# A change to a kernel

A Trainium2 kernel in Tile. Each change is traced through the code before it is run; then its result is given, and at the end why.

## The inputs

From the reference program:

~~~python
D_MODEL = 1024
BATCH = 1
SEQ = 512
DEPTH = 1
H_A = 8
DQK_A = D_MODEL // 16
DV_A = D_MODEL // 8
QK_A = H_A * DQK_A
V_A = H_A * DV_A
CHUNK = 64
CONV_K = 4
H_B = 8
HD_B = D_MODEL // 8
W_B = H_B * HD_B
QBLK = 128
D_FF = 4 * D_MODEL
EPS = 1e-6
IN_SIZES = (QK_A, QK_A, V_A, V_A, H_A, H_A, W_B, W_B, W_B, D_MODEL, D_MODEL)
IN_COLS = sum(IN_SIZES)
DEPTH_2 = 2
EXPAND = 2
MIX_WIDTH = EXPAND * D_MODEL
HG_WIDTH = MIX_WIDTH // 2
HG_HEAD_DIM = 128
HG_HEADS = HG_WIDTH // HG_HEAD_DIM
HG_CHUNK = 64
ATT_WIDTH = MIX_WIDTH - HG_WIDTH
ATT_HEAD_DIM = 64
ATT_HEADS = ATT_WIDTH // ATT_HEAD_DIM
ATT_KV_HEADS = max(1, ATT_HEADS // 8)
ATT_GROUP = ATT_HEADS // ATT_KV_HEADS
KV_WIDTH = ATT_KV_HEADS * ATT_HEAD_DIM
WINDOW = 128
ATT_BLOCK = 128
ATT_SCALE = 1.0 / math.sqrt(ATT_HEAD_DIM)
ROPE_THETA = 10000.0
NORM_EPS = 1e-6
NEG_INF = -1e30
LB_FLOOR = 1e-20
SPLIT_SIZES = (HG_WIDTH, HG_WIDTH, HG_WIDTH, HG_WIDTH, ATT_WIDTH, KV_WIDTH, KV_WIDTH, ATT_WIDTH)
def setup_inputs(seed=0):
    out = dict(first_inputs(seed))
    for name, value in second_inputs(seed + 1).items():
        if name != "x":
            out[name + "_2"] = value
    return out
def setup_inputs(seed=0):
    import zlib
    import numpy as np
    out = dict(_drawn_inputs(seed))
    spreads = {}
    factors = {'b_gate': 8.0, 'sb_q_norm_g': 2.842, 'lb_param_2': 8.0, 'sinks_2': 6.536}
    for name, (base, spread) in spreads.items():
        noise = np.random.default_rng([zlib.crc32(name.encode()), seed]).standard_normal(out[name].shape)
        drawn = base * np.exp(spread * noise) if base else spread * noise
        out[name] = jnp.asarray(drawn.astype(out[name].dtype))
    for name, factor in factors.items():
        out[name] = (out[name] * factor).astype(out[name].dtype)
    return out
~~~

## The kernel

This version passes the check below. Parts that the changes do not touch are left out, as marked.

~~~python
from contextlib import ExitStack
import numpy as np
import concourse.bass as bass
import concourse.tile as tile
from concourse import mybir
F32 = mybir.dt.float32
F32R = mybir.dt.float32r
I32 = mybir.dt.int32
U8 = mybir.dt.uint8
AF = mybir.ActivationFunctionType
ALU = mybir.AluOpType
PSUM = bass.MemoryType.PSUM
DRAM = bass.MemoryType.DRAM
P = 128
S = 512
D = 1024
NT = S // P
KT = D // P
EPS = 1e-6
EVP = 10000
WL = 5
WR = 6
BIG = 1e30
C_ID, C_SB, C_SWA, C_COS, C_SIN, C_HG, C_END = 0, 128, 256, 512, 640, 896, 1536
def constants():
    c = np.zeros((P, C_END), np.float32)
    p = np.arange(P)[:, None]
    f = np.arange(P)[None, :]
    c[:, C_ID:C_ID + P] = p == f
    c[:, C_SB:C_SB + P] = np.where(f >= p, np.float32(-BIG), np.float32(0))
    c[:, C_SWA:C_SWA + P] = np.where(f > p, np.float32(0), np.float32(BIG))
    c[:, C_SWA + P:C_SWA + 2 * P] = np.where(f <= p, np.float32(0), np.float32(BIG))
    s32 = np.arange(P)[:, None] % 32
    t32 = np.arange(32)[None, :]
    j16 = np.arange(16)[None, :]
    m = [np.tile(s32 == t32, (1, 4)), np.tile(s32 == 2 * j16, (1, 4))]
    for b in (2, 4, 8):
        m.append(np.tile(((s32 // b) % 2 == 0) & (t32 // b == s32 // b + 1), (1, 4)))
    m.append(np.tile(s32 < 16, (1, 64)))
    c[:, C_HG:C_END] = np.concatenate(m, 1)
    half = 32
    inv = np.power(np.float32(10000.0), -np.arange(half, dtype=np.float32) / np.float32(half)).astype(np.float32)
    ang = np.arange(S, dtype=np.float32)[:, None] * inv[None, :]
    cos = np.cos(ang).astype(np.float32) * np.float32(-0.125)
    sin = np.sin(ang).astype(np.float32) * np.float32(-0.125)
    cc = cos.reshape(NT, P, 32)
    ss = np.concatenate([-sin, sin], 1).reshape(NT, P, 64)
    c[:, C_COS:C_COS + 128] = cc.transpose(1, 0, 2).reshape(P, 128)
    c[:, C_SIN:C_SIN + 256] = ss.transpose(1, 0, 2).reshape(P, 256)
    return c
class Kern:
    def __init__(self, tc, ctx):
        self.tc = tc
        self.nc = tc.nc
        self.ctx = ctx
        self.cp = ctx.enter_context(tc.tile_pool(name="const", bufs=1))
        self.wp = ctx.enter_context(tc.tile_pool(name="w", bufs=1))
        self.hp = ctx.enter_context(tc.tile_pool(name="h", bufs=1))
        self.sp = ctx.enter_context(tc.tile_pool(name="small", bufs=1))
        self.mm = ctx.enter_context(tc.tile_pool(name="mm", bufs=2, space=PSUM))
        self.at = ctx.enter_context(tc.tile_pool(name="at", bufs=1, space=PSUM))
        self.dp = ctx.enter_context(tc.tile_pool(name="dram", bufs=1, space=DRAM))
        self.n = 0
        self.old, self.new = [], []
    def nm(self, s):
        self.n += 1
        return f"{s}{self.n}"
    def setup(self, cst):
        nc = self.nc
        self.cd = cst
        self.ident = self.cp.tile([P, P], F32, name="ident")
        self.ones = self.cp.tile([P, 1], F32, name="ones")
        nc.gpsimd.memset(self.ones, 1.0)
        self.nhalf = self.cp.tile([P, 1], F32, name="nhalf")
        nc.gpsimd.memset(self.nhalf, -0.5)
    def load_ident(self):
        self.nc.sync.dma_start(out=self.ident, in_=self.cd[:, C_ID:C_ID + P])
    def quad(self, dt=F32):
        return self.stp.tile([P, 4, S], dt, name=self.nm("qd"), tag="st", bufs=6)
    def psum(self, tag="xa", bufs=2):
        return self.at.tile([P, S], F32, name=self.nm(tag), tag=tag, bufs=bufs)
    def pmt(self):
        return self.mm.tile([P, S], F32, name=self.nm("mt"), tag="mt", bufs=1)
    def pmm(self):
        return self.mm.tile([P, S], F32, name=self.nm("mm"), tag="mm")
    def above(self, mark):
        return self.tc.high_priority(self.tc.cur_priority - mark + 4000)
    def small(self, w, tag=None, bufs=8, p=P):
        return self.sp.tile([p, w], F32, name=self.nm("sm"), tag=tag or f"sm{w}", bufs=bufs)
    def rsqrt(self, ms, tag=None, bufs=4):
        p, n = ms.shape[0], ms.shape[1]
        y = self.small(n, tag or f"rsy{n}", bufs, p)
        e = self.nhalf[:p, 0:1] if n == 1 else self.nhalf[:p, 0:1].to_broadcast([p, n])
        self.nc.gpsimd.tensor_tensor(y, ms, e, ALU.pow)
        return y
    def later(self, f):
        self.new.append(f)
    def flush(self, end=False):
        for f in self.old + (self.new if end else []):
            f()
        self.old, self.new = ([], []) if end else (self.new, [])
    def load_w(self, src, n=S, prio=20000):
        nc = self.nc
        out = []
        for ks in range(src.shape[0] // (2 * P)):
            raw = self.wp.tile([P, 2, S], F32, name=self.nm("wr"), tag="wr", bufs=WR)[:, :, :n]
            nc.sync.dma_start(out=raw, in_=src[ks * 2 * P:(ks + 1) * 2 * P, :].rearrange("(k p) n -> p k n", p=P))
            hi = self.wp.tile([P, 2, S], F32R, name=self.nm("wh"), tag="wh", bufs=6)[:, :, :n]
            lo = self.wp.tile([P, 2, S], F32R, name=self.nm("wl"), tag="wl", bufs=WL)[:, :, :n]
            with self.tc.high_priority(prio):
                nc.scalar.copy(hi, raw)
                nc.vector.tensor_tensor(lo, raw, hi.bitcast(F32), ALU.subtract)
            for k in range(2):
                out.append((hi[:, k, :], lo[:, k, :]))
        return out
    def mm3(self, ps, st, mv):
        nc = self.nc
        n = len(st)
        for k in range(n):
            (sh, sl), (mh, ml) = st[k], mv[k]
            nc.tensor.matmul(ps, sh, mh, start=(k == 0), stop=False)
            nc.tensor.matmul(ps, sh, ml, start=False, stop=False)
            nc.tensor.matmul(ps, sl, mh, start=False, stop=(k == n - 1))
    def gemm_a(self, src, evac, parts=1):
        w = self.load_w(src)
        n = S // parts
        for i in range(parts):
            t = slice(i * n, (i + 1) * n)
            for m in range(4):
                ps = self.pmm()[:, :n]
                c = slice(m * P, (m + 1) * P)
                self.mm3(ps, [(a[:, c], b[:, c]) for a, b in w], [(a[:, t], b[:, t]) for a, b in self.hT])
                with self.tc.high_priority(EVP):
                    evac(m, ps, t) if parts > 1 else evac(m, ps)
                    self.flush()
    def gemm_b(self, src, evac, n=S, x=None, w=None):
        w = w or self.load_w(src, n)
        x = x or self.hT
        for tb in range(NT):
            ps = self.pmm()
            c = slice(tb * P, (tb + 1) * P)
            self.mm3(ps[:, :n], [(a[:, c], b[:, c]) for a, b in x], [(a[:, :n], b[:, :n]) for a, b in w])
            with self.tc.high_priority(EVP):
                evac(tb, ps[:, :n])
                self.flush()
    def piece(self, src):
        t = self.wp.tile([P, 2, S], F32, name=self.nm("wr"), tag="wr", bufs=WR)
        self.nc.sync.dma_start(out=t, in_=src.rearrange("(k p) n -> p k n", p=P))
        return t
    def plus(self, t, src):
        self.nc.gpsimd.dma_start(out=t, in_=src.rearrange("(k p) n -> p k n", p=P), accum_op=ALU.add)
    def split_w(self, raw, prio=20000):
        nc = self.nc
        hi = self.wp.tile([P, 2, S], F32R, name=self.nm("wh"), tag="wh", bufs=6)
        lo = self.wp.tile([P, 2, S], F32R, name=self.nm("wl"), tag="wl", bufs=WL)
        with self.tc.high_priority(prio):
            nc.scalar.copy(hi, raw)
            nc.vector.tensor_tensor(lo, raw, hi.bitcast(F32), ALU.subtract)
        return [(hi[:, k, :], lo[:, k, :]) for k in range(2)]
    def seven(self, blk, aop, acc):
        nc = self.nc
        X = []
        def w_of(name):
            out = []
            for q in range(2):
                if name == "X":
                    t = self.piece(blk(0, 0, q))
                    self.plus(t, blk(0, 1, q))
                    X.append(t)
                elif name == "Y":
                    t = X[q]
                    self.plus(t, blk(1, 1, q))
                elif name == "Z":
                    t = X[q]
                    self.plus(t, blk(1, 0, q))
                elif name == "V":
                    t = self.piece(blk(0, 1, q))
                    self.plus(t, blk(1, 1, q))
                else:
                    t = self.piece(blk(int(name[0]), int(name[1]), q))
                out += self.split_w(t)
            return out
        def prod(ps, a, w, t, first):
            c = slice(t * P, (t + 1) * P)
            for k in range(4):
                (ah, al), (wh, wl) = (a[0][:, k, c], a[1][:, k, c]), w[k]
                kw = dict(stop=True, skip_group_check=True)
                nc.tensor.matmul(ps, ah, wh, start=(first and k == 0), **kw)
                nc.tensor.matmul(ps, ah, wl, start=False, **kw)
                nc.tensor.matmul(ps, al, wh, start=False, **kw)
        c = [None, None]
        x = [None, None]
        plan = [("X", "5", x, True, (1, 1, ALU.add)), ("11", "3", x, False, (0, 1, ALU.add)),
                ("00", "1", c, True, (0, 0, ALU.add)), ("10", "2", x, True, (0, 0, ALU.add)),
                ("Y", "6", c, False, (0, 1, ALU.subtract)), ("V", "7", c, False, (1, 1, ALU.subtract)),
                ("Z", "4", c, False, (1, 0, ALU.add))]
        for wn, an, bank, first, (i, j, op) in plan:
            w = w_of(wn)
            a = aop(an)
            for t in range(2):
                if first:
                    bank[t] = self.pmm() if bank is x else self.psum("xa")
                prod(bank[t], a, w, t, first)
                with self.tc.high_priority(EVP):
                    acc(i, t, j, bank[t], op)
    def new_T(self):
        hi = [self.hp.tile([P, 4, S], F32R, name=self.nm("hh"), tag="hh", bufs=2) for _ in range(2)]
        lo = [self.hp.tile([P, 4, S], F32R, name=self.nm("hl"), tag="hl", bufs=2) for _ in range(2)]
        return hi, lo
    def pairs(self, T):
        hi, lo = T
        return [(hi[k // 4][:, k % 4, :], lo[k // 4][:, k % 4, :]) for k in range(KT)]
    def split(self, hi, lo, src):
        self.nc.scalar.copy(hi, src)
        self.nc.vector.tensor_tensor(lo, src, hi.bitcast(F32), ALU.subtract)
    def bcast2(self, page, src):
        out = []
        for i in range(2):
            t = page()
            self.nc.sync.dma_start(out=t, in_=src[i * S:(i + 1) * S].partition_broadcast(P))
            out.append(t)
        return out
    def prep(self, gsrc, page, wk, T):
        nc = self.nc
        g = self.bcast2(page, gsrc)
        def do(tb, x):
            xn = [wk(), wk()]
            ss = [self.small(1, f"ss{i}", 4) for i in range(2)]
# ... lines 229 to 232 left out
            for i in range(2):
                nc.vector.scalar_tensor_tensor(xn[i], x[i], rs, g[i], ALU.mult, ALU.mult)
                ps = self.psum("xa" if i else "xb").rearrange("p (k t) -> p k t", k=4)
                for k in range(4):
                    nc.tensor.transpose(ps[:, k, :], xn[i][:, k * P:(k + 1) * P], self.ident)
                self.split(T[0][i][:, :, c], T[1][i][:, :, c], ps)
        return do
    def rms(self, ss):
        s = self.small(1, "rmss", 4)
        self.nc.gpsimd.tensor_scalar(s, ss[0], ss[1], EPS, ALU.add, ALU.add)
        return self.rsqrt(s)
def layer_consts(K, pool):
    nc = K.nc
    K.lc = pool
    lc = pool.tile([P, C_HG - C_SWA], F32, name="lcst")
    nc.sync.dma_start(out=lc, in_=K.cd[:, C_SWA:C_HG])
    K.band = lc[:, 0:2 * P]
    K.cos = lc[:, C_COS - C_SWA:C_COS - C_SWA + 128].rearrange("p (c d) -> p c d", c=NT)
    K.sin = lc[:, C_SIN - C_SWA:C_SIN - C_SWA + 256].rearrange("p (c d) -> p c d", c=NT)
    K.STs, K.Cs = [], []
    for i in range(2):
        K.STs.append(pool.tile([P, NT, P], F32, name=f"ST{i}"))
        K.Cs.append(pool.tile([P, NT, 32], F32, name=f"C{i}"))
    K.hgmask = pool.tile([P, 640], U8, name="hgmask")
    t0, t1 = K.STs[0].rearrange("p c t -> p (c t)"), K.STs[1].rearrange("p c t -> p (c t)")
    nc.sync.dma_start(out=t0, in_=K.cd[:, C_HG:C_HG + 512])
    nc.sync.dma_start(out=t1[:, :128], in_=K.cd[:, C_HG + 512:C_END])
    nc.vector.tensor_copy(K.hgmask[:, 0:512], t0)
    nc.vector.tensor_copy(K.hgmask[:, 512:640], t1[:, :128])
    for t in K.STs + K.Cs:
        nc.gpsimd.memset(t, 0.0)
def layer(K, l, xd, win, wout, gpost, lbp, ghead, sinks, out, gnext):
    nc, tc = K.nc, K.tc
    if True:
        def page(tag, bufs):
            return K.lp.tile([P, S], F32, name=K.nm("pg"), tag=tag, bufs=bufs)
        def ev():
            return page("ev", 4)
        def ha():
            return page("ha", 4)
        def hb():
            return page("hb", 4)
        lb = K.lc.tile([P, 2, 8], F32, name=f"lb{l}")
        nc.sync.dma_start(out=lb, in_=lbp)
        fl = K.lc.tile([P, 8], F32, name=f"fl{l}")
        om = K.lc.tile([P, 8], F32, name=f"om{l}")
# ... lines 279 to 281 left out
        else:
            mx = K.lc.tile([P, 8], F32, name="lbm")
            nc.vector.tensor_tensor(mx, lb[:, 0, :], lb[:, 1, :], ALU.max)
            e = K.lc.tile([P, 2, 8], F32, name="lbe")
            nc.vector.tensor_tensor(e[:, 0, :], lb[:, 0, :], mx, ALU.subtract)
            nc.vector.tensor_tensor(e[:, 1, :], lb[:, 1, :], mx, ALU.subtract)
            nc.scalar.activation(e, e, AF.Exp)
            s = K.lc.tile([P, 8], F32, name="lbs")
# ... lines 290 to 293 left out
            nc.vector.tensor_tensor(s, e[:, 0, :], e[:, 1, :], ALU.add)
            nc.vector.tensor_tensor(s, s, e[:, 0, :], ALU.subtract)
            nc.vector.tensor_scalar(fl, s, 1e-20, None, ALU.max)
            nc.vector.tensor_scalar(om, s, -1.0, 1.0, ALU.mult, ALU.add)
        gh = K.lc.tile([P, 1], F32, name=f"gh{l}")
        nc.sync.dma_start(out=gh, in_=ghead)
        snk = K.lc.tile([P, 16], F32, name=f"snk{l}")
        nc.sync.dma_start(out=snk, in_=sinks.partition_broadcast(P))
        nsnk = K.lc.tile([P, 16], F32, name=f"nsnk{l}")
        nc.vector.tensor_scalar(nsnk, snk, -1.0, None, ALU.mult)
        zh_d = K.dp.tile([S, D], F32, name=f"zh{l}")
        za_d = K.dp.tile([D, S], F32, name=f"za{l}")
        qh, fh, vh = {}, {}, {}
        def proj_q(c):
            quad = K.quad()
            def evac(m, ps):
                h = 4 * c + m
                sg = ev()
                nc.scalar.activation(sg, ps, AF.Sigmoid)
                q = quad[:, m, :]
                nc.vector.scalar_tensor_tensor(q, ps, om[:, h:h + 1], sg, ALU.mult, ALU.mult)
                qh[h] = q
            K.gemm_a(win[:, c * S:(c + 1) * S], evac)
        def proj_f(c):
            quad = K.quad()
            def evac(m, ps):
                h = 4 * c + m
                k, f = quad[:, m, :], page("f", 4)
                nc.scalar.activation(f, ps, AF.Sigmoid)
                nc.scalar.activation(k, ps, AF.Sigmoid, scale=-1.0)
                nc.vector.tensor_scalar(f, f, om[:, h:h + 1], fl[:, h:h + 1], ALU.mult, ALU.add)
                fh[h] = (f, k)
            K.gemm_a(win[:, D + c * S:D + (c + 1) * S], evac)
        def proj_i(c):
            quad = K.quad()
            tiles = [quad[:, i, :] for i in range(4)]
            def evac(tb, ps):
                nc.scalar.copy(tiles[tb], ps)
            K.gemm_b(win[:, 2 * D + c * S:2 * D + (c + 1) * S], evac)
            vh[c] = tiles
        def proj_zh(c):
            def evac(tb, ps):
                sg = ev()
                nc.scalar.activation(sg, ps, AF.Sigmoid)
                nc.vector.tensor_tensor(sg, ps, sg, ALU.mult)
                nc.sync.dma_start(out=zh_d[tb * P:(tb + 1) * P, c * S:(c + 1) * S], in_=sg)
            K.gemm_b(win[:, 3 * D + c * S:3 * D + (c + 1) * S], evac)
        on = {}
        def hgrn(h):
# ... lines 343 to 345 left out
            ST, C = K.STs[h % 2], K.Cs[h % 2]
            zs = page("zs", 2).rearrange("p (c d) -> p c d", c=NT)
            nc.sync.dma_start(out=zs, in_=zh_d[:, h * P:(h + 1) * P].rearrange("(c p) d -> p c d", p=P))
            qx = K.lp.tile([P, 16, 48], F32, name=K.nm("qx"), tag="qx", bufs=1)
            nc.scalar.copy(qx[:, :, 0:32], q.rearrange("p (n t) -> p n t", n=16))
            nc.vector.tensor_tensor(q, q, f, ALU.mult)
            nc.scalar.copy(qx[:, :, 32:48], q.rearrange("p (n t two) -> p n t two", n=16, two=2)[:, :, :, 1])
            pa, pb = K.psum("xa"), K.psum("xb")
            T, b = f, 1
            Cf = C.rearrange("p c t -> p (c t)")
            for lev in range(7):
# ... lines 357 to 366 left out
                elif b <= 8:
                    pl, o0 = (pb, 320) if b == 8 else (pa, 64 + P * lev)
                    for c in range(NT):
                        for j in range(4):
# ... lines 371 to 374 left out
                elif b == 16:
# ... lines 376 to 382 left out
                    for j in range(4):
                        r = slice(32 * j, 32 * j + 32)
                        nc.scalar.copy(ST[r, :, r], C[r, :, :])
                elif b == 32:
                    for c in range(NT):
# ... lines 388 to 391 left out
                    for j in range(2):
                        r = slice(64 * j, 64 * j + 32)
                        nc.scalar.copy(ST[r, :, 64 * j + 32:64 * j + 64],
                                       pb[64 + 32 * j:96 + 32 * j, 0:P].rearrange("p (c t) -> p c t", c=4))
                else:
                    for c in range(NT):
                        o = c * P
                        nc.tensor.matmul(pb[0:64, 64 * c:64 * c + 64], k[:, o:o + 64], q[:, o + 64:o + 128])
                    nc.scalar.copy(ST[0:64, :, 64:128], pb[0:64, 0:256].rearrange("p (c t) -> p c t", c=4))
                n = S // (2 * b)
                q4 = q.rearrange("p (n two b) -> p n two b", two=2, b=b)
# ... lines 403 to 408 left out
                T2 = K.lc.tile([P, n], F32, name=K.nm("T"), tag=f"T{n}", bufs=1 if n >= 128 else 2)
# ... lines 410 to 413 left out
            for c in range(NT - 1):
                nc.tensor.transpose(pk[:, c, :], k[:, c * P:(c + 1) * P], K.ident)
            nc.scalar.copy(kt[:, 0:3, :], pk[:, 0:3, :])
            pS = K.psum("xc", 1).rearrange("p (c d) -> p c d", c=NT)
            for c in range(NT - 1):
# ... lines 419 to 425 left out
            for c in range(NT):
                nc.tensor.matmul(po[:, c, :], ST[:, c, :], v[c][:, vc], start=True, stop=(c == 0))
                if c:
                    nc.tensor.matmul(po[:, c, :], q[:, c * P:(c + 1) * P], Ss[:, c - 1, :], start=False, stop=True)
            o = page("on", 8).rearrange("p (c d) -> p c d", c=NT)
            ss = K.small(NT, "hss", 4)
# ... lines 432 to 437 left out
            for c in range(NT):
                nc.vector.tensor_scalar(o[:, c, :], o[:, c, :], rs[:, c:c + 1], None, ALU.mult)
            on[h] = o
        cos, sin = K.cos, K.sin
        def rope(dst, ps, tb, nh):
            a = ev()[:, :nh * 64]
            p4 = ps.rearrange("p (h two d) -> p h two d", two=2, d=32)
            sw = p4[:, :, ::-1, :]
            cb = cos[:, tb:tb + 1, :].to_broadcast([P, 2 * nh, 32])
            sb = sin[:, tb, :].rearrange("p (o two d) -> p o two d", o=1, two=2).to_broadcast([P, nh, 2, 32])
            nc.vector.tensor_tensor(a.rearrange("p (h d) -> p h d", d=32), ps.rearrange("p (h d) -> p h d", d=32), cb, ALU.mult)
            nc.vector.tensor_tensor(dst.rearrange("p (h two d) -> p h two d", two=2, d=32), sw, sb, ALU.mult)
            nc.gpsimd.tensor_tensor(dst, dst, a, ALU.add)
        qT, kT, va = {}, [], []
        def proj_qa(c):
            Q = [K.quad(F32R) for _ in range(2)]
            for i in range(4):
                qT[4 * c + i] = [Q[e][:, i, :] for e in range(2)]
            def turn(tb, r):
                pt = K.pmt().rearrange("p (c d) -> p c d", c=4)
                for i in range(4):
                    nc.tensor.transpose(pt[:, i, :], r[:, i * P:(i + 1) * P], K.ident)
                w = slice(tb * P, (tb + 1) * P)
                for e in range(2):
                    a, b = slice(64 * e, 64 * e + 64), slice(64 - 64 * e, 128 - 64 * e)
                    nc.scalar.copy(Q[e][a, :, w], pt[a])
                    nc.vector.tensor_tensor(Q[e][b, :, w], pt[a], Q[e][a, :, w].bitcast(F32), ALU.subtract)
            def evac(tb, ps):
                r = ev()
                rope(r, ps, tb, 8)
                K.later(lambda: turn(tb, r))
            K.gemm_b(win[:, 4 * D + c * S:4 * D + (c + 1) * S], evac)
        def proj_kv():
            quad = K.quad(F32R)
            kT.extend((quad[:, i, :], quad[:, 2 + i, :]) for i in range(2))
            va.append(page("va", 1).rearrange("p (c d) -> p c d", c=NT))
            def turn(tb, r):
                r2 = ev()
                nc.scalar.copy(r2[:, 0:256].rearrange("p (h two d) -> p h two d", two=2, d=64),
                               r[:, 0:P].rearrange("p (h o d) -> p h o d", o=1, d=64).to_broadcast([P, 2, 2, 64]))
                pt = K.pmt().rearrange("p (c d) -> p c d", c=4)
                for i in range(2):
                    nc.tensor.transpose(pt[:, i, :], r2[:, i * P:(i + 1) * P], K.ident)
                hi, lo = quad[:, 0:2, tb * P:(tb + 1) * P], quad[:, 2:4, tb * P:(tb + 1) * P]
                nc.scalar.activation(hi, pt[:, 0:2, :], AF.Copy, scale=-8.0)
                nc.vector.scalar_tensor_tensor(lo, pt[:, 0:2, :], -8.0, hi.bitcast(F32), ALU.mult, ALU.subtract)
            def evac(tb, ps):
                nc.scalar.copy(va[0][:, tb, :], ps[:, P:2 * P])
                r = ev()
                rope(r[:, 0:P], ps[:, 0:P], tb, 2)
                K.later(lambda: turn(tb, r))
            K.gemm_b(win[:, 5 * D:5 * D + 256], evac, n=256)
        def proj_za(c):
            def evac(m, ps):
                sg = ev()
                nc.scalar.activation(sg, ps, AF.Sigmoid)
                nc.vector.tensor_tensor(sg, ps, sg, ALU.mult)
                r0 = c * S + m * P
                nc.sync.dma_start(out=za_d[r0:r0 + P, :], in_=sg)
            K.gemm_a(win[:, 5 * D + 256 + c * S:5 * D + 256 + (c + 1) * S], evac)
        oa = [page("f", 4) for _ in range(4)] + [page("on", 8) for _ in range(4)]
        def swa_pair(p):
            kv = p // 4
            zt = page("zs", 2)
            nc.sync.dma_start(out=zt, in_=za_d[p * P:(p + 1) * P, :])
            po = K.psum("xc", 1)
            for e in range(2):
# ... lines 505 to 509 left out
                for n in range(NT):
                    w = P if n == 0 else 2 * P
                    if n % 2 == 0:
                        psc = K.psum("xa").rearrange("p (n s) -> p n s", n=2)
                        for i in range(2):
                            wi = P if n + i == 0 else 2 * P
                            t1 = (n + i + 1) * P
                            for j in range(2):
# ... lines 518 to 593 left out
        def xt(tb, c):
            i = tb % 2 * 2 + c
            return y1[:, i, :] if tb < 2 else y2[i]
        def wo1(c):
            def evac(tb, ps):
                nc.scalar.copy(xt(tb, c), ps)
            K.gemm_b(wout[0:D, c * S:(c + 1) * S], evac, x=K.pairs(T1))
# ... lines 601 to 606 left out
        if gnext is not None:
            TN = K.new_T()
# ... lines 609 to 611 left out
            def evac(tb, ps):
                t = xt(tb, c)
                nc.vector.tensor_tensor(t, ps, t, ALU.add)
                a = K.small(1, f"yss{c}", 4)
                nc.scalar.activation(ev(), t, AF.Square, scale=D ** -0.5, accum_out=a)
                eng = nc.vector if gnext is None and c == 1 else nc.gpsimd
                eng.tensor_tensor(t, t, g2[c], ALU.mult)
                ssq[tb, c] = a
                if c == 1:
                    rs = K.rms([ssq[tb, 0], ssq[tb, 1]])
                    for i in range(2):
                        u, r = xt(tb, i), ev()
                        w = slice(i * S, (i + 1) * S)
                        nc.sync.dma_start(out=r, in_=xd[tb * P:(tb + 1) * P, w])
                        nc.vector.scalar_tensor_tensor(u, u, rs, r, ALU.mult, ALU.add)
                        nc.sync.dma_start(out=out[tb * P:(tb + 1) * P, w], in_=u)
                    if gnext is not None:
                        nxt(tb, [xt(tb, 0), xt(tb, 1)])
# ... lines 630 to 634 left out
def block1(K, xd, prm, win, wout, wup, wdown, bif, gmix, gmlp, out, gnext):
    nc, tc = K.nc, K.tc
    W = 516
    bctx = ExitStack()
    bp = bctx.enter_context(tc.tile_pool(name="b0", bufs=1, reuse_waits="tile"))
    md = K.dp.tile([8, S], F32, name="md")
    spd = K.dp.tile([8, 2, NT], F32, name="spd")
    def pager(pool):
        def page(tag, bufs, w=S):
            return pool.tile([P, W], F32, name=K.nm("pg"), tag=tag, bufs=bufs)[:, :w]
        return page
    mark = lambda: tc.cur_priority
    with ExitStack() as octx:
        opg = pager(octx.enter_context(tc.tile_pool(name="b1", bufs=1, reuse_waits="tile")))
        ev = lambda w=S: opg("ev", 4, w)
        ctx = ExitStack()
        ipg = pager(ctx.enter_context(tc.tile_pool(name="b1m", bufs=1, reuse_waits="tile")))
# ... lines 652 to 654 left out
        T = K.new_T()
        xs = []
        def load_x(tb):
            xs.append([page(), page()])
            for i in range(2):
                nc.sync.dma_start(out=xs[tb][i], in_=xd[tb * P:(tb + 1) * P, i * S:(i + 1) * S])
# ... lines 661 to 663 left out
        do(0, xs[0])
        w0 = K.load_w(win[0:S, D:D + S], prio=0)
        load_x(1)
        w0 += K.load_w(win[S:D, D:D + S], prio=0)
        do(1, xs[1])
        for tb in range(2, NT):
            load_x(tb)
            do(tb, xs[tb])
        K.hT = K.pairs(T)
        sbm = bp.tile([P, P], F32, name="sbm")
        nc.sync.dma_start(out=sbm, in_=K.cd[:, C_SB:C_SB + P])
        cw = bp.tile([P, 58], F32, name="prm")
        nc.sync.dma_start(out=cw, in_=prm)
        conv = cw[:, 0:32].rearrange("p (m j) -> p m j", j=4)
        bg = cw[:, 32:48]
        mg = cw[:, 48:56]
        gqk = bp.tile([P, 1], F32, name="gqk")
        nc.vector.scalar_tensor_tensor(gqk, cw[:, 56:57], float(P) ** -0.5, cw[:, 57:58], ALU.mult, ALU.mult)
        bt = bp.tile([P, 1], F32, name="bt")
        bt2 = bp.tile([P, 1], F32, name="bt2")
        nc.sync.dma_start(out=bt[0:8, :], in_=bif[0:8].rearrange("(p o) -> p o", o=1))
        nc.sync.dma_start(out=bt2[32:40, :], in_=bif[8:16].rearrange("(p o) -> p o", o=1))
        v1 = {}
        def proj_va(c):
            def evac(tb, ps):
                t = page(W).rearrange("p (h d) -> p h d", h=4)
                nc.gpsimd.memset(t[:, :, P:P + 1], 1.0)
                nc.scalar.copy(t[:, :, 0:P], ps.rearrange("p (h d) -> p h d", h=4))
                v1[tb, c] = t
            K.gemm_b(win[:, D + c * S:D + (c + 1) * S], evac, w=w0 if c == 0 else None)
        qk = {}
        def proj_qk(c):
            def evac(m, ps):
                j = 4 * c + m
                x = ev(W)
                nc.gpsimd.memset(x[:, 0:3], 0.0)
                nc.scalar.copy(x[:, 3:3 + S], ps)
                y = page()
                nc.vector.tensor_scalar(y, x[:, 0:S], conv[:, j, 0:1], None, ALU.mult)
                for i in range(1, 4):
                    nc.vector.scalar_tensor_tensor(y, x[:, i:i + S], conv[:, j, i:i + 1], y, ALU.mult, ALU.add)
                nc.scalar.activation(x[:, 0:S], y, AF.Sigmoid)
                nc.vector.tensor_tensor(y, y, x[:, 0:S], ALU.mult)
                qk[j] = y
            K.gemm_a(win[:, c * S:(c + 1) * S], evac)
        proj_va(0)
        proj_va(1)
        raw = ma()[:, :P].rearrange("p (k n) -> p k n", k=KT)
        nc.sync.dma_start(out=raw, in_=win[:, 3 * D:3 * D + 16].rearrange("(k p) n -> p k n", p=P))
        gw = K.wp.tile([P, 2, S], F32R, name="gw", tag="wh", bufs=6).rearrange("p k n -> p (k n)")
        nc.vector.memset(gw.bitcast(F32), 0.0)
        gw = gw.rearrange("p (k n) -> p k n", k=KT)
        for i in range(2):
            K.split(gw[:, :, 32 * i:32 * i + 8], gw[:, :, 64 + 32 * i:72 + 32 * i], raw[:, :, 8 * i:8 * i + 8])
        pg = K.pmm()
        for k in range(KT):
            nc.tensor.matmul(pg, gw[:, k, :], K.hT[k][0], start=(k == 0), stop=False)
            nc.tensor.matmul(pg, gw[:, k, :], K.hT[k][1], start=False, stop=(k == KT - 1))
        gl = ma()
        nc.scalar.copy(gl[0:40], pg[64:104])
        nc.vector.tensor_tensor(gl[0:40], pg[0:40], gl[0:40], ALU.add)
        pg = gl
        R = page()
# ... lines 727 to 732 left out
        nc.scalar.activation(e8, e8, AF.Ln, bias=1.0)
        nc.vector.scalar_tensor_tensor(fr, fr, 0.0, e8, ALU.min, ALU.subtract)
        a8 = R[0:8, :]
        mp = bp.tile([8, NT], F32, name="mp")
        nml = bp.tile([8, NT], F32, name="nml")
        nc.vector.memset(mp[:, 0:1], 0.0)
        for c in range(NT):
            w = slice(c * P, (c + 1) * P)
            nc.vector.tensor_tensor_scan(b8[:, w], fr[:, w], fr[:, w], 0.0, ALU.add, ALU.bypass)
        nc.vector.scalar_tensor_tensor(a8, pg[0:8, :], bt[0:8, :], b8, ALU.add, ALU.subtract)
        for c in range(NT):
            w = slice(c * P, (c + 1) * P)
            nc.vector.tensor_tensor_scan(M8[:, w], a8[:, w], a8[:, w], mp[:, c:c + 1], ALU.max, ALU.bypass)
            last = (c + 1) * P - 1
            nc.vector.tensor_scalar(nml[:, c:c + 1], M8[:, last:last + 1], -1.0, None, ALU.mult)
            if c < NT - 1:
                nc.vector.tensor_tensor(mp[:, c + 1:c + 2], M8[:, last:last + 1], b8[:, last:last + 1], ALU.add)
# ... lines 750 to 754 left out
        nc.scalar.activation(R[64:72, :], n8, AF.Exp, scale=-1.0)
        nc.sync.dma_start(out=md, in_=M8)
        nc.sync.dma_start(out=spd[:, 0, :], in_=mp)
        nc.sync.dma_start(out=spd[:, 1, :], in_=R[32:40, :].rearrange("p (c t) -> p c t", c=NT)[:, :, P - 1])
        sb_ = bp.tile([P, 8, 2, NT], F32, name="sb_")
        nc.sync.dma_start(out=sb_.rearrange("p h i c -> p (h i c)"), in_=spd.rearrange("h i c -> (h i c)").partition_broadcast(P))
        spc = bp.tile([P, 4, NT], F32, name="spc")
        for e in range(2):
            r = slice(64 * e, 64 * e + 64)
            nc.vector.tensor_copy(spc[r], sb_[r, e::2, 1, :])
        G = bp.tile([P, NT, P], F32, name="Gt")
        pt = K.psum("xc", 1).rearrange("p (c t) -> p c t", c=NT)
        for c in range(NT):
            nc.tensor.transpose(pt[:, c, :], R[:, c * P:(c + 1) * P], K.ident)
        nc.scalar.copy(G, pt)
        proj_qk(1)
        proj_qk(0)
        p0 = mark()
        ya = {}
        def ev_o(c):
            def evac(m, ps):
                y = opg("y", 8)
                nc.scalar.activation(y, ps, AF.Sigmoid)
                ya[4 * c + m] = y
            return evac
        def ev_ga(c):
            def evac(m, ps):
                h = 4 * c + m
                sg = ev()
                nc.scalar.activation(sg, ps, AF.Sigmoid, bias=bg[:, h:h + 1])
                nc.vector.tensor_tensor(ya[h], ya[h], sg, ALU.mult)
            return evac
        def gate(off, c, f):
            K.gemm_a(win[:, off + c * S:off + (c + 1) * S], f)
# ... lines 789 to 794 left out
        for c in range(NT - 1):
# ... lines 796 to 799 left out
            nc.vector.tensor_tensor(t.rearrange("p (h d) -> p h d", h=8), pt.rearrange("p (h d) -> p h d", h=8),
                                    G[:, c, 96:104].rearrange("p (h o) -> p h o", o=1).to_broadcast([P, 8, 64]), ALU.mult)
            ktw.append(t)
        def mlstm_pair(j):
            pS = K.psum("xc", 1)[:, :3 * 129].rearrange("p (c d) -> p c d", c=3)
# ... lines 805 to 815 left out
            for e in range(2):
                h = 2 * j + e
                r = slice(64 * e, 64 * e + 64)
                Mb = ma()
                nc.sync.dma_start(out=Mb, in_=md[h, :].partition_broadcast(P))
                Wt = ma()
                for c in range(NT):
# ... lines 823 to 839 left out
                for c in range(NT):
                    w = slice(c * P, (c + 1) * P)
                    o = nd[c // 2][:, c % 2, :]
                    nc.tensor.matmul(o, Wt[:, w], v1[c, h // 4][:, h % 4, :], start=True, stop=(c == 0))
                    if c:
                        nc.tensor.matmul(o, qi[r, (c - 1) * P:c * P], Ss[r, c - 1, :], start=False, stop=True)
                    if c % 2:
                        for i in range(2):
# ... lines 848 to 854 left out
                nc.vector.scalar_tensor_tensor(ms, ms, 1.0 / P, dd, ALU.mult, ALU.mult)
                nc.vector.tensor_scalar(ms, ms, EPS, None, ALU.add)
                rs = K.rsqrt(ms)
                nc.vector.tensor_tensor(rs, rs, dd, ALU.mult)
                for c in range(NT):
                    nc.vector.tensor_scalar(hs[:, c, :], nd[c // 2][:, c % 2, 0:P], rs[:, c:c + 1], None, ALU.mult)
                K.later(lambda h=h, hs=hs: finish(h, hs))
        def finish(h, hs):
            pt = K.psum("xc", 1)
            for c in range(NT):
                nc.tensor.transpose(pt[:, c * P:(c + 1) * P], hs[:, c, :], K.ident)
            nc.vector.scalar_tensor_tensor(ya[h], pt, mg[:, h:h + 1], ya[h], ALU.mult, ALU.mult)
        for j in range(4):
            mlstm_pair(j)
        K.flush(True)
        hp.__exit__(None, None, None)
        ctx.close()
        ctx = octx
        bq = octx.enter_context(tc.tile_pool(name="b1s", bufs=1, reuse_waits="tile"))
        ipg = pager(bq)
        qb, ks, kb, vb, rq = {}, {}, {}, {}, {}
        def proj_qkb(c, is_q):
            quad = bq.tile([P, 4, S], F32, name=K.nm("qk"), tag="q" if is_q else "k", bufs=2)
            def turn(tb, k):
                pt = K.pmt().rearrange("p (h t) -> p h t", h=4)
                for m in range(4):
                    nc.tensor.transpose(pt[:, m, :], k[:, m * P:(m + 1) * P], K.ident)
                o = quad[:, :, tb * P:(tb + 1) * P]
                if is_q:
                    nc.scalar.copy(o, pt)
                else:
                    nc.scalar.activation(o, pt, AF.Copy, scale=gqk)
            def evac(tb, ps):
                k, sq = ipg("kt", 3), ev()
                nc.scalar.copy(k, ps)
                nc.scalar.activation(sq, ps, AF.Square)
                ms = K.small(4, "qms", 4)
                nc.vector.tensor_reduce(ms, sq.rearrange("p (h d) -> p h d", h=4), axis=mybir.AxisListType.X, op=ALU.add)
                nc.vector.tensor_scalar(ms, ms, 1.0 / P, EPS, ALU.mult, ALU.add)
                rs = K.rsqrt(ms, "rsq" if is_q else "rsk", 8)
                if is_q:
                    rq[c, tb] = rs
                else:
                    k3 = k.rearrange("p (h d) -> p h d", h=4)
                    nc.vector.tensor_tensor(k3, k3, rs.rearrange("p (h o) -> p h o", o=1).to_broadcast([P, 4, P]), ALU.mult)
                K.later(lambda: turn(tb, k))
            o = (3 if is_q else 4) * D + 16 + c * S
            K.gemm_b(win[:, o:o + S], evac)
            for m in range(4):
                (qb if is_q else kb)[4 * c + m] = quad[:, m, :]
        def proj_vb(c):
            tiles = [ipg("v", 8) for _ in range(NT)]
            def evac(tb, ps):
                nc.scalar.copy(tiles[tb], ps)
            o = 5 * D + 16 + c * S
            K.gemm_b(win[:, o:o + S], evac)
            vb[c] = tiles
        yb = {}
        def stick(h):
# ... lines 914 to 917 left out
            A = []
            for tb in range(NT):
# ... lines 920 to 929 left out
                nc.vector.tensor_tensor(be[:, :n], be[:, :n], ke[:, 1:n + 1], ALU.mult)
                A.append(be)
            y = K.psum("xc", 1)
            for sb in range(NT):
# ... lines 934 to 937 left out
                at = ipg("at", 2)[:, :n]
                nc.scalar.copy(at, pt)
                nc.tensor.matmul(y[:, sb * P:], vt[sb][:, vc], at, start=(sb == 0), stop=(sb == NT - 1))
            if h < 4:
                yb[h] = ipg("yb", 4)
                nc.vector.tensor_copy(yb[h], y)
            else:
                o = gb[h]
                nc.vector.tensor_tensor(o, y, o, ALU.mult)
                nc.vector.tensor_tensor(ya[h], ya[h], o, ALU.add)
        gb = {}
        def ev_gb0(m, ps):
            sg = ev()
            nc.scalar.activation(sg, ps, AF.Sigmoid, bias=bg[:, 8 + m:9 + m])
            o = yb.pop(m)
            nc.vector.tensor_tensor(o, o, sg, ALU.mult)
            nc.vector.tensor_tensor(ya[m], ya[m], o, ALU.add)
        def ev_gb1(m, ps):
            gb[4 + m] = ipg("yb", 4)
            nc.scalar.activation(gb[4 + m], ps, AF.Sigmoid, bias=bg[:, 12 + m:13 + m])
        proj_qkb(0, True)
        proj_qkb(0, False)
        proj_vb(0)
        p1 = mark()
        proj_vb(1)
        proj_qkb(1, False)
        proj_qkb(1, True)
        K.flush(True)
        with K.above(p1):
            for h in range(4):
                stick(h)
        p3 = mark()
        gate(7 * D + 16, 0, ev_gb0)
        gate(7 * D + 16, 1, ev_gb1)
        with K.above(p3):
            for h in range(4, 8):
                stick(h)
        T = K.new_T()
        for h in range(8):
            K.split(T[0][h // 4][:, h % 4, :], T[1][h // 4][:, h % 4, :], ya[h])
    bctx.close()
    K.stp = K.ctx.enter_context(tc.tile_pool(name="st", bufs=1, reuse_waits="tile"))
    with ExitStack() as ctx:
        st = ctx.enter_context(tc.tile_pool(name="b2", bufs=1, reuse_waits="tile"))
        def wk2():
            return st.tile([P, S], F32, name=K.nm("wk"), tag="wk", bufs=8)
        x1 = [K.quad(), K.quad()]
        def xt(tb, c):
            return x1[tb // 2][:, tb % 2 * 2 + c, :]
        TM = [[K.quad(F32R) for _ in range(2)] for _ in range(2)]
        do = K.prep(gmlp, wk2, wk2, TM)
        def wo(c):
            def evac(tb, ps):
                w = slice(c * S, (c + 1) * S)
                t = xt(tb, c)
                nc.sync.dma_start(out=t, in_=xd[tb * P:(tb + 1) * P, w])
                nc.vector.tensor_tensor(t, ps, t, ALU.add)
                if c == 1:
                    do(tb, [xt(tb, 0), xt(tb, 1)])
            K.gemm_b(wout[:, c * S:(c + 1) * S], evac, x=K.pairs(T))
        wo(0)
        wo(1)
        K.hT = K.pairs(TM)
        hid = {}
        def up(i):
            r = st.tile([P, 4, S], F32, name=K.nm("hr"), tag="hr", bufs=4)
            def evac(m, ps, t=slice(0, S)):
                nc.scalar.activation(r[:, m, t], ps, AF.Relu)
                nc.vector.tensor_tensor(r[:, m, t], r[:, m, t], r[:, m, t], ALU.mult)
            K.gemm_a(wup[:, i * S:(i + 1) * S], evac, 2 if i == 0 else 1)
            hid[i] = r
        def down2(i, nxt=None):
            A = [[hid[i + k][:, :, 256 * t:256 * t + 256] for k in range(2)] for t in range(2)]
            tmp = {}
            n = [0]
            def t4():
                return st.tile([P, 4, 256], F32, name=K.nm("ta"), tag="ta", bufs=2)
            def diff(name, a, b, op):
                tmp[name] = t4()
                nc.vector.tensor_tensor(tmp[name], a, b, op)
                return tmp[name]
            def aop(name):
                if name == "5":
                    src = diff("5", A[1][0], A[1][1], ALU.subtract)
                elif name == "3":
                    diff("6", tmp["5"], A[0][0], ALU.subtract)
                    src = diff("3", tmp["6"], A[0][1], ALU.add)
                elif name == "6":
                    src = tmp["6"]
                elif name == "7":
                    src = diff("7", A[0][0], A[1][0], ALU.subtract)
                else:
                    src = {"1": A[0][0], "2": A[0][1], "4": A[1][1]}[name]
                if nxt:
                    o = K.stp.tile([P, 2, 4, 256], F32R, name=K.nm("ao"), tag="st", bufs=6)
                else:
                    tag = ("hh", "hl")[n[0] % 2]
                    n[0] += 1
                    o = K.hp.tile([P, 2, 4, 256], F32R, name=K.nm("ao"), tag=tag, bufs=2)
                K.split(o[:, 0], o[:, 1], src)
                return o[:, 0], o[:, 1]
            def blk(k, j, q):
                r0 = (i + k) * S + q * 2 * P
                return wdown[r0:r0 + 2 * P, j * S:(j + 1) * S]
            def acc(k, t, j, ps, op):
                tb = 2 * k + t
                x = xt(tb, j)
                nc.vector.tensor_tensor(x, x, ps, op)
                if nxt:
                    left[tb, j] -= 1
                    if left[tb, j] == 0:
                        nc.sync.dma_start(out=out[tb * P:(tb + 1) * P, j * S:(j + 1) * S], in_=x)
                        if left[tb, 1 - j] == 0:
                            nxt(tb, [xt(tb, 0), xt(tb, 1)])
            left = {(tb, j): (2, 1)[tb // 2] if j == 0 else 2 for tb in range(NT) for j in range(2)}
            K.seven(blk, aop, acc)
        for i in range(3):
            up(i)
        down2(0)
        up(3)
        up(4)
        down2(2)
        for i in range(5, 8):
            up(i)
        down2(4)
        TN = K.new_T()
        nxt = K.prep(gnext, wk2, wk2, TN)
        down2(6, nxt)
        K.hT = K.pairs(TN)
_INS = ["x", "cst", "prm", "w_in", "w_out", "w_up", "w_down", "b_if", "norm_mix_g", "norm_mlp_g",
        "w_in_2", "w_out_2", "g_pre_2", "g_post_2", "lb", "gh", "sinks_2"]
def program(tc, x, cst, prm, w_in, w_out, w_up, w_down, b_if, gmix, gmlp,
            w_in_2, w_out_2, g_pre, g_post, lb, gh, sinks, out):
    with ExitStack() as ctx:
        K = Kern(tc, ctx)
        K.setup(cst)
        x1 = K.dp.tile([S, D], F32, name="xs1")
        x2 = K.dp.tile([S, D], F32, name="xs2")
        block1(K, x[0], prm, w_in[0], w_out[0], w_up[0], w_down[0], b_if[0], gmix[0], gmlp[0], x1, g_pre[0])
        layer_consts(K, ctx.enter_context(tc.tile_pool(name="lc", bufs=1, reuse_waits="tile")))
        K.lp = ctx.enter_context(tc.tile_pool(name="lp", bufs=1, reuse_waits="tile"))
        for l, (a, b) in enumerate(((x1, x2), (x2, out[0]))):
            layer(K, l, a, w_in_2[l], w_out_2[l], g_post[l], lb, gh[l], sinks[l], b, g_pre[1] if l == 0 else None)
def layout(inputs):
    a = {k: np.ascontiguousarray(v) for k, v in inputs.items()}
    col = lambda v: v.reshape(-1, P).T
    a["prm"] = np.ascontiguousarray(np.concatenate(
        [a["conv_w"][0].reshape(4, 8, P).transpose(2, 1, 0).reshape(P, 32), col(a["b_gate"][0]),
         col(a["mlstm_norm_g"][0]), col(a["sb_q_norm_g"][0]), col(a["sb_k_norm_g"][0])], 1))
    a["lb"] = np.ascontiguousarray(a["lb_param_2"].reshape(2, 8, P).transpose(2, 0, 1))
    a["gh"] = a["g_head_2"].reshape(2, P, 1)
    a["cst"] = constants()
    return a
def kernel(**inputs):
    import concourse.bacc as bacc
    from concourse.bass_utils import run_bass_kernel_spmd
    a = layout(inputs)
    nc = bacc.Bacc("TRN2", target_bir_lowering=False, num_devices=1, dynamic_dma_scratch_size=4096)
    arrays, args = {}, []
    for name in _INS:
        arrays[f"in_{name}_dram"] = a[name]
        args.append(nc.dram_tensor(f"in_{name}_dram", a[name].shape, mybir.dt.from_np(a[name].dtype),
                                   kind="ExternalInput").ap())
    args.append(nc.dram_tensor("out_0_dram", (1, S, D), F32, kind="ExternalOutput").ap())
    with tile.TileContext(nc, schedule_with_timeline_sim=True) as tc:
        program(tc, *args)
    r = run_bass_kernel_spmd(nc, [arrays], core_ids=[0])
    return r.results[0]["out_0_dram"]
~~~

## The check

Each version is built for the chip and then run in the instruction-level simulator with its race detector on. The run must end, and the outputs must be finite and agree with the reference within bounds. A version can fail by a data race, a semaphore race, a deadlock, NaN or inf, wrong values, a read of memory that it has not written, or a refusal by the build. The simulator fills memory that was never written with NaN and refuses most reads of bytes that still belong to an earlier tile. Tile gives a tile its slot at its first write; tiles of one tag take their slots in the order in which the code first writes them, while other ready work may be reordered; a deadlock over slots is found when the kernel is built.

## Change 1, to the kernel above

~~~diff
--- before.py
+++ after.py
@@ -143,8 +143,8 @@
             with self.tc.high_priority(EVP):
                 evac(tb, ps[:, :n])
                 self.flush()
-    def piece(self, src):
-        t = self.wp.tile([P, 2, S], F32, name=self.nm("wr"), tag="wr", bufs=WR)
+    def piece(self, src, t=None):
+        t = t or self.wp.tile([P, 2, S], F32, name=self.nm("wr"), tag="wr", bufs=WR)
         self.nc.sync.dma_start(out=t, in_=src.rearrange("(k p) n -> p k n", p=P))
         return t
     def plus(self, t, src):
@@ -157,14 +157,14 @@
             nc.scalar.copy(hi, raw)
             nc.vector.tensor_tensor(lo, raw, hi.bitcast(F32), ALU.subtract)
         return [(hi[:, k, :], lo[:, k, :]) for k in range(2)]
-    def seven(self, blk, aop, acc):
+    def seven(self, blk, aop, acc, wx):
         nc = self.nc
         X = []
         def w_of(name):
             out = []
             for q in range(2):
                 if name == "X":
-                    t = self.piece(blk(0, 0, q))
+                    t = self.piece(blk(0, 0, q), wx())
                     self.plus(t, blk(0, 1, q))
                     X.append(t)
                 elif name == "Y":
@@ -191,8 +191,8 @@
         c = [None, None]
         x = [None, None]
         plan = [("X", "5", x, True, (1, 1, ALU.add)), ("11", "3", x, False, (0, 1, ALU.add)),
-                ("00", "1", c, True, (0, 0, ALU.add)), ("10", "2", x, True, (0, 0, ALU.add)),
-                ("Y", "6", c, False, (0, 1, ALU.subtract)), ("V", "7", c, False, (1, 1, ALU.subtract)),
+                ("00", "1", c, True, (0, 0, ALU.add)), ("Y", "6", c, False, (0, 1, ALU.subtract)),
+                ("10", "2", x, True, (0, 0, ALU.add)), ("V", "7", c, False, (1, 1, ALU.subtract)),
                 ("Z", "4", c, False, (1, 0, ALU.add))]
         for wn, an, bank, first, (i, j, op) in plan:
             w = w_of(wn)
@@ -981,6 +981,8 @@
         st = ctx.enter_context(tc.tile_pool(name="b2", bufs=1, reuse_waits="tile"))
         def wk2():
             return st.tile([P, S], F32, name=K.nm("wk"), tag="wk", bufs=8)
+        def wx():
+            return st.tile([P, 2, S], F32, name=K.nm("wx"), tag="wx", bufs=3)
         x1 = [K.quad(), K.quad()]
         def xt(tb, c):
             return x1[tb // 2][:, tb % 2 * 2 + c, :]
@@ -1050,7 +1052,7 @@
                         if left[tb, 1 - j] == 0:
                             nxt(tb, [xt(tb, 0), xt(tb, 1)])
             left = {(tb, j): (2, 1)[tb // 2] if j == 0 else 2 for tb in range(NT) for j in range(2)}
-            K.seven(blk, aop, acc)
+            K.seven(blk, aop, acc, wx)
         for i in range(3):
             up(i)
         down2(0)
~~~

### Trace

1. The diff, in order.
- `piece` takes an optional `t`. It allocates from tag `wr` only if none is given, then issues the same sync DMA.
- `seven` gets a parameter `wx`, and the two X pieces of a call now come from `wx()`.
- `plan` moves ("Y","6",c) ahead of ("10","2",x). This touches tags `wr`, `wh`, `wl`, `mm`, `ta`, `st`, `hh`, `hl`, and the order of `acc` calls.
- `wx()` allocates [P,2,S] F32 in pool `b2`, tag `wx`, three buffers.
- `down2` passes `wx`.

2. `t = t or self.wp.tile(...)`. For "11", "00", "10" and "V", `t` is None and the old allocation happens. For X, `t` is the tile from `wx()`, which is not None. The expression asks for its truth value; an ordinary object, or one whose length is its first dimension 128, is true. If it were false, a `wr` tile would be taken and the buffer would be as before. Either value gives a [128,2,512] F32 destination for `src.rearrange("(k p) n -> p k n", p=P)` of 256 by 512. Only a raising truth test would matter, and nothing printed shows one.

3. Who writes the X bytes before they are read? `piece(blk(0,0,q), wx())` writes the whole tile, `plus(t, blk(0,1,q))` accumulates through gpsimd, and `split_w` reads it. The Trainium skill's DMA page requires accumulate to be issued from GpSimd and to wait for the earlier DMA's semaphore. `accum_op` is on `nc.gpsimd.dma_start`, and the write, the accumulate and the reads all name one tile, so Tile puts waits between them. `X.append(t)` stores that same tile, so Y and Z find it as `X[q]`.

4. In-place updates. X holds B00+B01, Y adds B11, and Z adds B10. Does the move disturb that sequence? Y still follows X and precedes Z. "10" loads its own `wr` piece of blk(1,0) and never touches X. Y's accumulate must wait for the scalar copy and the vector subtract of X's split, both traced earlier on the same tile. The values are unchanged.

5. PSUM sums. With P for each product, bank x gives:
- "5": (1,1) += P5.
- "3": (0,1) += P5+P3.

Bank c gives:
- "1": c = P1 and (0,0) += P1.
- "6": c = P1+P6 and (0,1) -= c.
- "7": c = P1+P6+P7 and (1,1) -= c.
- "4": (1,0) += c+P4.

The moved "2" starts a fresh x and adds P2 to (0,0). Bank c is opened by `start=(first and k == 0)` in "1", before "6" adds to it. The Trainium skill's PSUM page says a first_mm clears bits only in its own bank and quadrants. The x tiles of "2" (tag `mm`) and the c tiles (tag `xa`) are live together, so they are in different banks. "2" between "6" and "7" therefore clears nothing of c. Reads of c between accumulations are ordered by Tile with the next matmul into the same tile.

6. Temporaries in `aop`. The order is now 5,3,1,6,2,7,4. `tmp["6"]` is made in the "3" call, before "6" asks for it. The two `ta` slots go:
- "5" takes slot 0 and "6" takes slot 1.
- "3" takes slot 0 after the split of 5 and the diff for 6 have read it.
- "7" takes whichever of the slots of "3" or "6" is free.

Both are released by splits traced before "7". The operand tiles `o` alternate hh/hl by count, so 5 is hh, 3 hl, 1 hh, 6 hl, 2 hh, 7 hl and 4 hh. Each is read only by its own split and its own two prods. In the last call `o` uses `st`: six slots less two for x1 leaves four, freed as up(7) finishes with TM. No cycle arises.

7. The counters `left`. For tb 0, they start at (0,0)=2 and (0,1)=2. "3" makes (0,1)=1, "1" makes (0,0)=1, "6" makes (0,1)=0, which stores that half. The test `left[tb, 1 - j] == 0` sees 1 and calls nothing. "2" then makes (0,0)=0, stores, sees 0 and calls `nxt`. For tb 2, "5" gives (1,1)=1, "7" gives 0 with (1,0) still 1, and "4" gives 0 and calls `nxt`. Each block gets exactly one `nxt`, after both halves are complete. tb 1 and 3 follow the same counts.

8. Can `nxt` lock the slots? For tb 0 it is traced in "2", while c[0] and c[1] hold both `xa` buffers until the acc of "4". Its i=1 transposes want `xa`. What do "7" and "4" need that `nxt` could hold? They need `wr`, `wh`, `wl`, `st`, `ta` and the c banks. `nxt` holds `wk` (2 for g, 4 for tb 0 and 1, out of 8), small tiles, `xb` and TN's hh/hl. These sets are disjoint in the last call, where `o` comes from `st`. So "7" and "4" can be scheduled ahead, c is released, and the transposes follow. The omitted lines of `prep` are partly hidden; the printed ones add no other pool.

9. Slots of `wx`. There are four calls with two tiles each. Call 1 takes slots 0 and 1, and call 2 takes slot 2 plus one freed by call 1's Z split. A middle call does likewise, and call 4's tiles 6 and 7 wait for earlier tiles' Z splits. Each wait is on work traced earlier and not dependent on the newcomer. `wr` loses its two long holders, so six slots serve short-lived pieces. `wh` 6 and `wl` 5 still take two per product, released by earlier prods. Y before "10" needs only X's splits and these slots.

10. Space. `wx` adds 3 x 4096 = 12288 B. Pool `b2` becomes wk 16384, hr 32768, ta 8192 and wx 12288, in all 69632. Pools kept throughout are wp 24576+24576+20480 = 69632, hh/hl 32768 and st 49152, in all 151552, plus const about 576. That gives 221760 before the small tiles. The limit is roughly 229376 less the 4096 scratch asked for, about 225,100, which leaves about 3,400 for `small`.

11. That margin needs a firmer comparison. The later layer phase keeps the same permanent pools. Its `lp` has ev 4, ha 4, hb 4, f 4, zs 2, on 8 and va 1, or 27 x 2048 = 55296, plus qx 3072. Its `lc` has lcst 2560, ST 4096, C 1024, hgmask 640, T tags about 2560 and small constants about 704, or 11584. The sum is 69952, which exceeds 69632 by 320 B. Hidden lines can only add tags there, apart from ha/hb, whose use lies largely in them. The unmodified version fits that phase beside the same small pool, so the enlarged `b2` fits too.

12. Weighing. No printed line yields a failure. The riskiest access is Y's accumulate into the long-lived `wx` tile; it is closed by `X.append(t)` and the tile's tracked reads in `split_w`. The early `nxt` is closed by the counts of step 7 and the disjoint slots of step 8. What remains is the close space total and the truth test. A pass is the forecast.

Verdict before the run: it passes the check (chance of passing: 90 in 100).

### Result

The version passed the check. It also gave the right result on a Trainium2 chip.

## Why change 1 passed

A near version was refused by the build:

~~~text
ValueError: only gpsimd can initiate dmas that cast (dtypes that differ, or float32r to float32r), but attempted to cast in_=AP(tensor=DRamTensorHandle(name='in_w_in_dram', shape=VecI64([1, 1024, 8208]), dtype=dt.float32r, base_partition=0, manual_sbuf_range=None, manual_base_name=None, donated_from=None), offset=1024, ap=[[8208, 128], [1050624, 2], [1, 512]], const_val=None, runtime_checks=(), dep_tracking_offset=None) to out=AP(tensor=Tile(name='wr17_132', shape=VecI64([128, 2, 512]), dtype=dt.float32r, base_partition=0, manual_sbuf_range=None, manual_base_name=None, donated_from=None), offset=0, ap=[[1024, 128], [512, 2], [1, 512]], const_val=None, runtime_checks=(), dep_tracking_offset=N [cut]
~~~

From that version to this one (the hunks that bear on the fault; 4 others are left out):

~~~diff
--- before.py
+++ after.py
@@ -103,5 +104,13 @@
         out = []
         for ks in range(src.shape[0] // (2 * P)):
-            out += self.split_w(self.piece(src[ks * 2 * P:(ks + 1) * 2 * P, :], F32R), prio)
+            raw = self.wp.tile([P, 2, S], F32, name=self.nm("wr"), tag="wr", bufs=WR)[:, :, :n]
+            nc.sync.dma_start(out=raw, in_=src[ks * 2 * P:(ks + 1) * 2 * P, :].rearrange("(k p) n -> p k n", p=P))
+            hi = self.wp.tile([P, 2, S], F32R, name=self.nm("wh"), tag="wh", bufs=6)[:, :, :n]
+            lo = self.wp.tile([P, 2, S], F32R, name=self.nm("wl"), tag="wl", bufs=WL)[:, :, :n]
+            with self.tc.high_priority(prio):
+                nc.scalar.copy(hi, raw)
+                nc.vector.tensor_tensor(lo, raw, hi.bitcast(F32), ALU.subtract)
+            for k in range(2):
+                out.append((hi[:, k, :], lo[:, k, :]))
         return out
     def mm3(self, ps, st, mv):
@@ -135,9 +144,7 @@
                 evac(tb, ps[:, :n])
                 self.flush()
-    def wtile(self, dt):
-        return self.wp.tile([P, 2, S], dt, name=self.nm("wr"), tag="wr", bufs=WR)
-    def piece(self, src, dt=F32):
-        t = self.wtile(dt)[:, :, :src.shape[1]]
-        self.nc.sync.dma_start(out=t, in_=src.bitcast(dt).rearrange("(k p) n -> p k n", p=P))
+    def piece(self, src, t=None):
+        t = t or self.wp.tile([P, 2, S], F32, name=self.nm("wr"), tag="wr", bufs=WR)
+        self.nc.sync.dma_start(out=t, in_=src.rearrange("(k p) n -> p k n", p=P))
         return t
     def plus(self, t, src):
@@ -145,12 +152,11 @@
     def split_w(self, raw, prio=20000):
         nc = self.nc
-        hi = self.wp.tile([P, 2, S], F32R, name=self.nm("wh"), tag="wh", bufs=6)[:, :, :raw.shape[2]]
-        lo = raw if raw.dtype == F32R else self.wtile(F32R)
-        raw = raw.bitcast(F32)
+        hi = self.wp.tile([P, 2, S], F32R, name=self.nm("wh"), tag="wh", bufs=6)
+        lo = self.wp.tile([P, 2, S], F32R, name=self.nm("wl"), tag="wl", bufs=WL)
         with self.tc.high_priority(prio):
             nc.scalar.copy(hi, raw)
             nc.vector.tensor_tensor(lo, raw, hi.bitcast(F32), ALU.subtract)
         return [(hi[:, k, :], lo[:, k, :]) for k in range(2)]
-    def seven(self, blk, aop, acc):
+    def seven(self, blk, aop, acc, wx):
         nc = self.nc
         X = []
@@ -172,5 +178,5 @@
                     self.plus(t, blk(1, 1, q))
                 else:
-                    t = self.piece(blk(int(name[0]), int(name[1]), q), F32R)
+                    t = self.piece(blk(int(name[0]), int(name[1]), q))
                 out += self.split_w(t)
             return out
~~~

The weight path holds because its DMAs move plain fp32. In this version `piece` loads a tile declared `F32` from an unbitcast `src`. `load_w` does the same with its own `raw`. The F32R tiles `hi` and `lo` are written only by `nc.scalar.copy(hi, raw)` and the vector subtract, never by a sync DMA.

The near version used `src.bitcast(dt)` with a destination from `wtile(F32R)`, both on `nc.sync.dma_start`. The message names exactly that: `in_w_in_dram` as float32r, going to a `wr` tile as float32r, with "only gpsimd can initiate dmas that cast". The rule is stated by the message and agrees with the Trainium skill's DMA page, where a float32r destination always casts and a cast needs GpSimd. The `in_w_in_dram` source and the [128, 2, 512] tile fit its `load_w` call. The F32R pieces of `seven` break the same rule, but the refusal came first (not run).

The reorder of `plan` holds on its own grounds. `tmp["6"]` is made in the "3" call, bank c is opened in "1", "10" touches neither X nor c, and Y still precedes Z on the tile kept by `X.append(t)`.

The trace in hindsight. The forecast was right. Steps 4 to 7 decided the reorder: the bank sums, the `ta` order and the `left` counts recount as written, with one `nxt` per block. Step 2 names the F32 destination, the fact that separates this version from the refused one, but no step tests the cast rule. Step 10 recounts to 69632, 151552 and 221760, leaving about 3,400; step 11 recounts to 69952, 320 more. Step 2 guessed the truth value of a tile; step 8 leaned on left-out lines of `prep`, and step 11 on left-out uses of `ha` and `hb`. The pass settles that `t or` does not raise, that the space suffices and that the build finds no slot deadlock.

To carry over. When a change retypes or reroutes a loaded tile, check the dtypes on both sides of its DMA and the issuing engine: a float32r destination counts as a cast, which only GpSimd may issue. When products are reordered, recount which bank, temporary and in-place weight each one needs.
